# A change to a kernel

A Trainium2 kernel in raw Bass. Each change is traced through the code before it is run; then its result is given, and at the end why.

## The inputs

From the reference program:

~~~python
D_MODEL = 1024
BATCH = 1
SEQ = 1024
DEPTH = 2
DEC_BATCH = 8
DEC_SEQ = 4
PAST_LEN = 1024
PAGE_SIZE = 128
N_SELF = DEPTH // 2
MLSTM_HEADS = 8
MLSTM_DK = D_MODEL // 16
MLSTM_DV = D_MODEL // 8
MLSTM_CHUNK = 128
SB_HEADS = 16
SB_HEAD_DIM = D_MODEL // SB_HEADS
SB_BLOCK = 128
SB_BIAS_INIT = -6.0
D_FF = 4 * D_MODEL
EPS = 1e-6
kernel_name = 'yoco_mlstm_stickbreak_step'
_drawn_inputs = setup_inputs
def setup_inputs(seed: int = 0) -> dict:
    key = jax.random.key(seed)
    ks = jax.random.split(key, 24)
    f32 = jnp.float32
    n_pages = PAST_LEN // PAGE_SIZE
    n_used = DEC_BATCH * n_pages
    n_phys = n_used + (n_used + 3) // 4
    n_cross = DEPTH - N_SELF
    in_a = 2 * MLSTM_HEADS * MLSTM_DK + 2 * MLSTM_HEADS * MLSTM_DV + 2 * MLSTM_HEADS
    sbw = SB_HEADS * SB_HEAD_DIM
    def nrm(k, shape, scale=1.0):
        return jax.random.normal(k, shape, f32) * scale
    def gain(k, shape):
        return 1.0 + 0.02 * jax.random.normal(k, shape, f32)
    page_table = jax.random.permutation(ks[7], n_phys)[:n_used].reshape(DEC_BATCH, n_pages).astype(jnp.int32)
    return {
        'x_prompt': nrm(ks[0], (BATCH, SEQ, D_MODEL)),
        'x_sample': nrm(ks[1], (DEC_BATCH, DEC_SEQ, D_MODEL)),
        'state_c': nrm(ks[2], (N_SELF, DEC_BATCH, MLSTM_HEADS, MLSTM_DK, MLSTM_DV), 0.1),
        'state_n': nrm(ks[3], (N_SELF, DEC_BATCH, MLSTM_HEADS, MLSTM_DK), 0.1),
        'state_m': nrm(ks[4], (N_SELF, DEC_BATCH, MLSTM_HEADS)),
        'cache_k': nrm(ks[5], (n_phys, PAGE_SIZE, SB_HEADS, SB_HEAD_DIM)),
        'cache_v': nrm(ks[6], (n_phys, PAGE_SIZE, SB_HEADS, SB_HEAD_DIM)),
        'page_table': page_table,
        'norm_mix': gain(ks[8], (DEPTH, D_MODEL)),
        'norm_mlp': gain(ks[9], (DEPTH, D_MODEL)),
        'w_in_a': nrm(ks[10], (N_SELF, D_MODEL, in_a), D_MODEL ** -0.5),
        'b_i': nrm(ks[11], (N_SELF, MLSTM_HEADS), 0.1),
        'b_f': 3.0 + 3.0 * jax.random.uniform(ks[12], (N_SELF, MLSTM_HEADS), f32),
        'head_norm_a': gain(ks[13], (N_SELF, MLSTM_HEADS, MLSTM_DV)),
        'w_out_a': nrm(ks[14], (N_SELF, MLSTM_HEADS * MLSTM_DV, D_MODEL), (MLSTM_HEADS * MLSTM_DV) ** -0.5),
        'norm_kv': gain(ks[15], (D_MODEL,)),
        'w_kv': nrm(ks[16], (D_MODEL, 2 * sbw), D_MODEL ** -0.5),
        'w_q_b': nrm(ks[17], (n_cross, D_MODEL, sbw), D_MODEL ** -0.5),
        'w_out_b': nrm(ks[18], (n_cross, sbw, D_MODEL), sbw ** -0.5),
        'sb_bias': SB_BIAS_INIT + 0.5 * jax.random.normal(ks[22], (n_cross, SB_HEADS), f32),
        'w_up': nrm(ks[19], (DEPTH, D_MODEL, D_FF), D_MODEL ** -0.5),
        'w_down': nrm(ks[20], (DEPTH, D_FF, D_MODEL), D_FF ** -0.5),
        'norm_final': gain(ks[21], (D_MODEL,)),
    }
def setup_inputs(seed=0):
    import zlib
    import numpy as np
    out = dict(_drawn_inputs(seed))
    spreads = {}
    factors = {'head_norm_a': 5.031,
     'norm_kv': 8.189,
     'norm_final': 7.521,
     'cache_k': 3.092,
     'norm_mlp': 3.968}
    for name, (base, spread) in spreads.items():
        noise = np.random.default_rng([zlib.crc32(name.encode()), seed]).standard_normal(out[name].shape)
        drawn = base * np.exp(spread * noise) if base else spread * noise
        out[name] = __import__('jax').numpy.asarray(drawn.astype(out[name].dtype))
    for name, factor in factors.items():
        out[name] = (out[name] * factor).astype(out[name].dtype)
    return out
~~~

## The kernel

This version passes the check below. Parts that the changes do not touch are left out, as marked.

~~~python
from contextlib import ExitStack
import concourse.bass as bass
from concourse import mybir
ALU = mybir.AluOpType
ACT = mybir.ActivationFunctionType
AX = mybir.AxisListType
F32 = mybir.dt.float32
F32R = mybir.dt.float32r
BF16 = mybir.dt.bfloat16
I32 = mybir.dt.int32
P = 128
D = 1024
KT = D // P
# ... lines 14 to 28 left out
SG, ROWS = 4, 32
# ... lines 30 to 39 left out
    def sem(self, name):
        self.sems.append(self.nc.alloc_semaphore(name=f"p{self.number}_{name}"))
        return self.sems[-1]
# ... lines 43 to 46 left out
        self.eng, self.sem, self.n, self.base = eng, sem, 0, 0
# ... lines 48 to 56 left out
def weight_sems(sem):
    w = Fields()
    w.loaded = [sem("w_loaded0"), sem("w_loaded1")]
# ... lines 60 to 62 left out
def weight_turns(eng, stages, panel):
    n = tiles = before = 0
    for turns, panels in stages:
        per, per_tiles = len(panels), sum(x[1] for x in panels)
        assert per % 2 == 0 or (turns == 1 and panels is stages[-1][1])
        def turn(i, last, n0=n, t0=tiles, panels=panels, per=per, per_tiles=per_tiles):
            done = 0
            for j, (src, k, *gain) in enumerate(panels):
# ... lines 71 to 74 left out
        before = panels[-1][1]
        if turns > 1:
            with eng.Fori(1, turns) as i:
                turn(i, before)
        n, tiles = n + per * turns, tiles + per_tiles * turns
def load_panel(sp, m, w, slot, ap):
    sp.dma_start(m.wraw[slot][:, :].rearrange("p (k j) -> p k j", j=ap.shape[-1]), ap).then_inc(w.loaded[slot], 16)
# ... lines 82 to 94 left out
def split_panel(pool, m, w, n, slot, gain, clear=None):
    pool.sem_inc(w.pool_passed, 1)
    if gain is not None:
        wv = m.wraw[slot][:, :].rearrange("p (k j) -> p k j", k=KT)
        pool.tensor_tensor(wv, wv, gain[:, :].unsqueeze(2).broadcast_to([P, KT, P]), ALU.mult).then_inc(w.gained, 1)
        pool.wait_ge(w.gained, n + 1)
        pool.sem_inc(w.pool_passed, 1)
    pool.tensor_copy(m.whi[slot][:, :], m.wraw[slot][:, :]).then_inc(w.hi, 1)
    pool.wait_ge(w.hi, n + 1)
    if clear is not None:
        clear()
    pool.tensor_tensor(m.wlo[slot][:, :], m.wraw[slot][:, :], f32(m.whi[slot][:, :]), ALU.subtract)\
        .then_inc(w.split, 1)
def weight_splits(pool, m, w, stages, clear=lambda i, src: None):
    def panel(i, n, in_slot, slot, tiles, src, gain=None):
        if not isinstance(n, int) or n >= 2:
            pool.wait_ge(w.loaded[slot], (in_slot + 1) * 16)
            pool.wait_ge(w.tile_ready, tiles)
            split_panel(pool, m, w, n, slot, gain, lambda: clear(i, src))
    weight_turns(pool, stages, panel)
class Head:
    def __init__(self, own, panels):
        self.w, self.s, self.spilled, self.panels = weight_sems(own.sem), norm_sems(own.sem), own.sem("h_spilled"), panels
def head_loads(sp, m, head, w=None, panels=0):
    for slot, (ap, _) in enumerate(head.panels):
        if w is not None:
            sp.wait_ge(w.split, panels - (panels + slot + 1) % 2)
        load_panel(sp, m, head.w, slot, ap)
def head_splits(pool, m, head, w=None, tiles=(0, 0)):
    for slot, (_, gain) in enumerate(head.panels):
        pool.wait_ge(head.w.loaded[slot], 16)
        if w is not None:
            pool.wait_ge(w.tile_ready, tiles[slot])
        split_panel(pool, m, head.w, slot, slot, gain)
def dense_tile(pe, whi, wlo, nk, off, xhi, xlo, t, bank):
    width = 1024 // nk
    last = None
# ... lines 132 to 136 left out
        last = pe.matmul(bank[:, 0:TW], wl, xh, start=False, stop=(k == nk - 1))
    return last
def dense_panel(pe, m, w, n, slot, before, x_ready=None):
# ... lines 140 to 145 left out
def dense_first(pe, m, w, n, slot, before, x, between=None, at=KT // 2, bank0=0):
    pe.wait_ge(w.split, n + 1)
    for k in range(KT):
        if k == at and between is not None:
# ... lines 150 to 169 left out
def norm_act_hi(act, m, s, h, gain):
    for k in range(KT):
        act.activation(m.xhi[:, k, :], h[:, k, :], ACT.Copy, scale=1.0 if gain is None else gain[:, k:k + 1])\
# ... lines 173 to 202 left out
def norm_act_rs(act, m, s, bank0=3):
    for t in range(NT):
        act.wait_ge(s.sum, t + 1)
        act.activation(m.rs[:, t * TW:(t + 1) * TW], m.bank[bank0 + t][:, 0:TW], ACT.Ln, bias=m.eps[:, 0:1],
                       scale=1.0 / D).then_inc(s.ln, 1)
    act.wait_ge(s.ln, NT)
    act.activation(m.rs[:, :], m.rs[:, :], ACT.Exp, scale=-0.5).then_inc(s.rs, 1)
def start(nc, m, own):
    AT_DVE = 3
    TO = [3, 6, NB]
    with ExitStack() as c:
# ... lines 214 to 228 left out
        def _(sp):
            for b in range(NB):
# ... lines 231 to 233 left out
                if b == TO[0] - 1:
                    load_panel(sp, m, w, 0, m.heads[0].panels[0][0])
            load_panel(sp, m, w, 1, m.heads[0].panels[1][0])
# ... lines 237 to 256 left out
        def _(pool):
# ... lines 258 to 277 left out
            def split(slot):
                pool.wait_ge(w.loaded[slot], 16)
                split_panel(pool, m, w, slot, slot, None)
# ... lines 281 to 287 left out
            for j in range(SG):
                rows = slice(j * ROWS, (j + 1) * ROWS)
                v = m.new_mask[rows, :, :].rearrange("r g (b s) -> r g b s", b=SB)
# ... lines 291 to 352 left out
        def _(act):
# ... lines 354 to 359 left out
            def high(t):
# ... lines 361 to 364 left out
                for k in range(KT):
                    act.activation(m.xhi[:, k, ts], m.h[:, k, ts], ACT.Copy, scale=m.g_mix[0][:, k:k + 1]).then_inc(s.hi, 1)
# ... lines 367 to 413 left out
def final(nc, m, own):
    SLOTS = 3
    with ExitStack() as c:
        rows = [own.tensor(f"y_rows{i}", [P, D]) for i in range(SLOTS)]
# ... lines 418 to 435 left out
        def _(act):
            def rms(b):
                n = blocks_of(b)[1]
                act.wait_ge(summed, b + 1)
                act.activation(rs[0:n, b:b + 1], part[0:n, b, 0:1], ACT.Ln, bias=m.eps[0:n, 0:1], scale=1.0 / D).then_inc(ln, 1)
                act.wait_ge(ln, b + 1)
                act.activation(rs[0:n, b:b + 1], rs[0:n, b:b + 1], ACT.Exp, scale=-0.5).then_inc(rs_ready, 1)
# ... lines 443 to 453 left out
        def _(dve):
            dve.wait_ge(gain_in, 16)
            def scale(b):
# ... lines 457 to 460 left out
                for half in range(2):
                    cols = slice(512 * half, 512 * half + 512)
                    dve.scalar_tensor_tensor(out=rows[b % SLOTS][0:n, cols], in0=m.bank[(2 * b + half) % 8][0:n, :],
                                             scalar=rs[0:n, b:b + 1], in1=gain[0:n, cols], op0=ALU.mult, op1=ALU.mult)\
                        .then_inc(scaled, 1)
            for b in range(NB):
# ... lines 467 to 469 left out
                if b:
                    scale(b - 1)
            scale(NB - 1)
        @block.sync
        def _(sp):
            sp.dma_start(gain[:, :], m.d["norm_final"].rearrange("(o f) -> o f", o=1).broadcast_to([P, D])).then_inc(gain_in, 16)
            for b in range(NB):
# ... lines 477 to 479 left out
                sp.dma_start(dst, rows[b % SLOTS][0:n, :]).then_inc(stored[b % SLOTS], 16)
            for i in range(SLOTS):
                sp.wait_ge(stored[i], 16 * len(range(i, NB, SLOTS)))
def mixer_a(nc, m, own):
# ... lines 484 to 496 left out
    PANELS = [(0, x) for x in range(4)] + [x for stage in PANELS_AT for x in stage]
# ... lines 498 to 528 left out
    TURN_NO = {x: i for i, x in enumerate(TURNS)}
# ... lines 530 to 538 left out
    with ExitStack() as c:
# ... lines 540 to 563 left out
        filled = own.sem("fills")
        spilled, gathered = m.heads[0].spilled, own.sem("pages_gathered")
        chain, achain, picked = own.sem("dve_step"), own.sem("act_step"), own.sem("gates_picked")
# ... lines 567 to 583 left out
        panels = [(lambda i: last128, NT)] + [panel_in(*x) for x in PANELS]
        stages = [(1, panels)]
        TILES = sum(x[1] for x in panels)
# ... lines 587 to 601 left out
        def _(sp):
# ... lines 603 to 607 left out
            for slot in (1, 0):
                sp.wait_ge(w.split, len(panels) - slot)
                load_panel(sp, m, m.heads[1].w, slot, m.heads[1].panels[slot][0])
            sp.wait_ge(gathered, 16 * SB * NPG)
        @block.gpsimd
        def _(pool):
            pool.memset(pick[:, :], 0.0).then_inc(filled, 1)
            pool.wait_ge(filled, 1)
            pool.affine_select(out=pick[:, 0:HA], in_=pick[:, 0:HA], compare_op=ALU.not_equal, fill=1.0, base=-112,
                               pattern=[[-1, HA]], channel_multiplier=1).then_inc(filled, 1)
            pool.affine_select(out=pick[:, 32:40], in_=pick[:, 32:40], compare_op=ALU.not_equal, fill=1.0, base=-120,
                               pattern=[[-1, HA]], channel_multiplier=1).then_inc(filled, 1)
            pool.memset(stack[:, :], 0.0).then_inc(filled, 1)
            pool.memset(reset[:, :], 1.0).then_inc(filled, 1)
            pool.memset(tokg[:, :, :], 1.0).then_inc(filled, 1)
            pool.memset(vtok[:, :, :, :], 1.0).then_inc(filled, 1)
            pool.memset(qsel[:, :], 0.0).then_inc(filled, 1)
            pool.memset(ss[:, :, :], 1.0).then_inc(filled, 1)
            pool.wait_ge(filled, 9)
            pool.memset(reset[:, 0:SEQ].rearrange("h (c t) -> h c t", t=P)[:, :, 0:1], 0.0).then_inc(filled, 1)
            pool.memset(reset[:, SEQ:T].rearrange("h (b t) -> h b t", t=ST)[:, :, 0:1], 0.0).then_inc(filled, 1)
            pool.wait_ge(filled, 11)
            weight_splits(pool, m, w, stages)
            for i, slot in enumerate((1, 0)):
                pool.wait_ge(m.heads[1].w.loaded[slot], 16)
                pool.wait_ge(w.tile_ready, TILES - NT * slot)
                split_panel(pool, m, m.heads[1].w, i, slot, None)
        @block.tensor
        def _(pe):
            def third(tau, part):
# ... lines 638 to 644 left out
                for kk in range(*THIRDS[part]):
                    wh, wl = m.whi[n % 2][:, kk * P:(kk + 1) * P], m.wlo[n % 2][:, kk * P:(kk + 1) * P]
                    xh, xl = m.xhi[:, kk, t * TW:(t + 1) * TW], m.xlo[:, kk, t * TW:(t + 1) * TW]
                    pe.matmul(bank[:, 0:TW], wh, xh, start=(kk == 0), stop=False)
                    pe.matmul(bank[:, 0:TW], wh, xl, start=False, stop=False)
                    last = pe.matmul(bank[:, 0:TW], wl, xh, start=False, stop=(kk == KT - 1))
                if part == len(THIRDS) - 1:
                    last.then_inc(w.tile_ready, 1)
            def turn(x):
                no = TURN_NO[x]
                if no >= 2:
                    pe.wait_ge(turn_read_dve if BY_DVE[no - 2] else turn_read, READS_BEFORE[TURNS[no - 2]] + 1)
                bank = m.bank[5 + no % 2]
# ... lines 658 to 750 left out
            pe.wait_ge(filled, 3)
# ... lines 752 to 789 left out
        def _(act):
# ... lines 791 to 807 left out
            act.activation(stack[64:64 + HA, :], mt, ACT.Exp, scale=-1.0).then_inc(stack_act, 1)
# ... lines 809 to 846 left out
            def rows(x):
# ... lines 848 to 890 left out
            def inverse_rms(p):
                act.wait_ge(ss_ready, p + 1)
                act.activation(ss[:, :, :], ss[:, :, :], ACT.Ln, bias=m.eps[:, 0:1], scale=1.0 / DV).then_inc(r_ready, 1)
                act.wait_ge(r_ready, 2 * p + 1)
                act.activation(ss[:, :, :], ss[:, :, :], ACT.Exp, scale=-0.5).then_inc(r_ready, 1)
            for p in range(HP + 1):
# ... lines 897 to 899 left out
                for i, (x, _) in enumerate(PLANS[p]):
                    if x[0] == "u":
                        decay(x)
                    elif x[0] in ("k", "v"):
                        rows(x)
# ... lines 905 to 910 left out
                    if i == 1 and p == HP:
                        output_gates(HP - 1)
                        act.wait_ge(turn_read_dve, READS_BEFORE["out", 0, (1, 2)] + 1)
                        for y in range(HIGHS):
                            act.activation(m.xhi[:, early_place(y), :], m.h[:, y, :], ACT.Copy).then_inc(achain, 1)
# ... lines 916 to 934 left out
        def _(dve):
            step = Pipe(dve, chain)
# ... lines 937 to 965 left out
            dve.wait_ge(filled, 11)
# ... lines 967 to 1099 left out
            def gate_out(x):
                _, p, (h2, g) = x
                b0, nb = GROUPS[g]
                dve.wait_ge(turned, TURN_NO[x] + 1)
                dve.wait_ge(o_ready, 2 * p + h2 + 1)
                t0, n = (b0 * P, nb * P) if b0 < NC else (SEQ, NS)
                gate = m.h[:, 2 * p + h2, t0:t0 + n]
                dve.scalar_tensor_tensor(out=gate, in0=m.bank[5 + TURN_NO[x] % 2][:, 0:n], scalar=ghead[:, 2 * p + h2:2 * p + h2 + 1],
                                         in1=gate, op0=ALU.mult, op1=ALU.mult).then_inc(turn_read_dve, 1)
            for p in range(HP + 1):
                if 0 < p < HP:
                    denominators(p - 1)
                    sums(p - 1)
                for i, (x, fill) in enumerate(PLANS[p]):
                    if x[0] == "wsp":
                        weigh_queries(p, x[2])
                    elif x[0] == "scores":
                        if x[2] == 0:
                            weigh_keys(p)
                        weigh_scores(p, x[2])
                    elif x[0] == "dc":
                        add_states(p, x[2])
                    elif x[0] == "dcs":
                        add_states_sample(p, x[2])
                    elif x[0] == "out":
                        gate_out(x)
                    done = [tau_of(p, t) for t, part in fill if part == len(THIRDS) - 1]
                    if p == HP - 1 and i == len(PLANS[p]) - 1:
                        assert len(done) == 3
                        denominators(p)
                        read_out(done[0])
                        sums(p)
                        read_out(done[1])
                        scale_heads(p)
                        read_out(done[2])
                    else:
                        for tau in done:
                            read_out(tau)
                    if i == 4 and 0 < p < HP:
                        scale_heads(p - 1)
def mixer_b(nc, m, own):
    PAIRS = HB // 2
    GROUPS = [(0, 4), (4, 4), (8, 1)]
    SLOTS, RING = NC, 8
    PB, PAGES = 8, 2
    HALF = NPG // 2
    TILE_AT = [7, 6, 5, 4, 3, 2, 1, 0]
    CHUNKS = [[(512, (t + 1) * P), (0, 512)] if t >= 4 else [(0, (t + 1) * P)] for t in TILE_AT]
    CHUNK0 = [sum(len(x) for x in CHUNKS[:n]) for n in range(SLOTS + 1)]
# ... lines 1149 to 1158 stand in the diff
    TILES = 3 * NT
    assert sum(THIRDS_AT) == TILES * len(THIRDS)
    EARLY, LAST = -2, SLOTS * PAIRS + 1
    OUT_FROM, OUT_K = SLOTS * (PAIRS - 1) + 5, PAIRS - 1
    HALVES_AT = {OUT_FROM - 1: range(0, 2), OUT_FROM: range(2, 5), OUT_FROM + 1: range(5, OUT_K)}
    OUT_LAST_TILE = {SLOTS * PAIRS - 1: range(0, 3), SLOTS * PAIRS: range(3, OUT_K)}
    def at(table, s, default=None):
        out = []
        for back in (-1, 0, 1):
            p, n = s // SLOTS - back, s % SLOTS + back * SLOTS
            if 0 <= p < PAIRS and n in table:
                out.append((p, table[n]))
        return out
    def turns_of(s):
        p, n = divmod(s, SLOTS)
        rows = [(kind, q, y) for q, kind in at(ROWS_AT, s) for y in range(3)]
        rows += [("new", q, g) for q, g in at(NEW_AT, s)]
        pages = [("page", p, (g, half, j)) for p, (g, half) in at(KEYS_AT, s) for j in range(SG)]
        last = s - PACK_AFTER
        packs = []
        if 0 <= last < SLOTS * PAIRS:
            p, n = divmod(last, SLOTS)
            packs = [("pack", p, (n, c)) for c in range(len(PACKS[n]))]
        sat = [("sat", p, (g, x)) for p, g in at(SAT_AT, s) for x in range(3)]
        out = []
        for i in range(max(len(pages), len(packs))):
            out += pages[i:i + 1] + packs[i:i + 1]
        return rows + out + sat + [("ys", p, g) for p, g in at(YS_AT, s)]
    OUT_SKIP = sum(len(turns_of(s)) for s in range(OUT_FROM, LAST)) - OUT_K
    TURNS = [x for s in range(EARLY, LAST) for x in turns_of(s)]
    TURN_NO = {x: i for i, x in enumerate(TURNS)}
    with ExitStack() as c:
        sb = own.tensor
        q, k = [sb(f"q{i}", [P, T]) for i in range(2)], [sb(f"k{i}", [P, T]) for i in range(2)]
        vst = sb("v_next", [P, T])
        krow, vrow = sb("k_rows", [P, NB, P]), [sb(f"v_rows{i}", [P, NB, P]) for i in range(2)]
        a = [sb(f"weights{i}", [P, 512]) for i in range(RING)]
        aT = [sb(f"weights_t{i}", [P, 512]) for i in range(2)]
        sticks = [m.sq[i] for i in range(2)]
        a_s, omb_s = sb("weights_sample", [P, T]), m.acc
        asT = sb("weights_sample_t", [P, NB, P])
        pages = [sb(f"pages{i}", [P, PAGES, P]) for i in range(PB)]
        kpT = [sb(f"page_keys_t{i}", [P, 512]) for i in range(SG)]
        qd = sb("q_sample", [P, SB, ROWS])
        ys = sb("y_sample_rows", [P, P])
        bias, nbias = m.bias, sb("minus_bias", [P, HB])
        sbias, nsbias = m.sbias, sb("minus_bias_sample", [P, PAIRS])
        w, s = m.heads[2].w, m.heads[2].s
        spilled = m.heads[2].spilled
        after = m.heads[3]
        y_hi, y_x = own.sem("y_hi_ready"), own.sem("y_split")
        filled, chain = own.sem("fills"), own.sem("dve_step")
        turned, turn_read = own.sem("turned"), own.sem("turn_read")
        stored_v, stored_k = own.sem("v_rows_stored"), own.sem("k_rows_stored")
        z_ready, gates_ready, scanned, a_ready = own.sem("z_ready"), own.sem("gates_ready"), own.sem("scanned"), own.sem("weights_ready")
        pv_ready, y_ok = own.sem("pv_ready"), own.sem("y_tile")
        page_in, v_used = [own.sem(f"pages_in{i}") for i in range(PB)], own.sem("value_pages_used")
        qd_ready, zs_done, gates_s = own.sem("q_sample_ready"), own.sem("zs_by_seq"), own.sem("gates_s_ready")
        scanned_s, as_ready = own.sem("scanned_s"), own.sem("weights_s_ready")
        pvs_done, ys_read, ys_ok = own.sem("pvs_by_seq"), own.sem("ys_rows_ready"), own.sem("ys_tile")
        wq_v = m.d["w_q_b"][0].rearrange("(k p) (m j) -> m p k j", p=P, j=P)
        wkv_v = m.d["w_kv"].rearrange("(k p) (m j) -> m p k j", p=P, j=P)
        panels = []
        for pp in range(PAIRS):
            panels += [(lambda i, pp=pp: wq_v[pp], NT, m.g_mix[1]),
                       (lambda i, pp=pp: wkv_v[pp], NT, m.g_kv),
                       (lambda i, pp=pp: wkv_v[pp + 8], NT, m.g_kv)]
        kp_d, vp_d = (x[0].rearrange("(c p) (q h) e -> q p c (h e)", p=P, h=2) for x in (m.d["k_prompt"], m.d["v_prompt"]))
        ks_d, vs_d = (x.rearrange("b t (q h) e -> q (b t) (h e)", h=2) for x in (m.d["k_sample"], m.d["v_sample"]))
        ck_d, cv_d = (x.rearrange("(b g) s (q h) e -> q b s g (h e)", b=2 * SB, h=2) for x in (m.k_pages, m.v_pages))
        block = c.enter_context(nc.Block())
        def hr(h2):
            return slice(h2 * DH, (h2 + 1) * DH)
        def quad(j):
            return slice(j * ROWS, (j + 1) * ROWS)
        QUARTERS = NPG // PAGES
        LOADS = 2 * SB * QUARTERS
        def load_of(l):
            p, x = divmod(l, LOADS)
            g, x = divmod(x, LOADS // 2)
            kind, x = divmod(x, LOADS // 4)
            if kind == 0:
                half, x = divmod(x, 2 * SG)
                j, part = divmod(x, 2)
                return p, "keys", g, 2 * half + part, j
            quarter, j = divmod(x, SG)
            return p, "values", g, quarter, j
        def load_no(p, kind, g, quarter, j):
            at_ = 8 * (quarter // 2) + 2 * j + quarter % 2 if kind == "keys" else LOADS // 4 + quarter * SG + j
            return p * LOADS + g * (LOADS // 2) + at_
        def unit_no(p, n, x, h2):
            return 2 * (p * CHUNK0[SLOTS] + CHUNK0[n] + x) + h2
        UNITS = [(p, n, x, h2) for p in range(PAIRS) for n in range(SLOTS) for x in range(len(CHUNKS[n])) for h2 in range(2)]
        def a_block(p, n, kb, h2):
            x = 0 if len(CHUNKS[n]) == 1 or kb >= 4 else 1
            c0 = CHUNKS[n][x][0]
            return a[unit_no(p, n, x, h2) % RING][:, kb * P - c0:(kb + 1) * P - c0]
        @block.sync
        def _(eng):
            def weights(n):
                if n >= 2:
                    eng.wait_ge(w.split, n - 1)
                eng.dma_start(m.wraw[n % 2][:, :].rearrange("p (k j) -> p k j", j=P), panels[n][0](0))\
                    .then_inc(w.loaded[n % 2], 16)
            for n in range(2, 4):
                weights(n)
            def load_page(l):
                p, kind, g, quarter, j = load_of(l)
                if l >= PB:
                    pu, was, gu, qu, ju = load_of(l - PB)
                    if was == "keys":
                        eng.wait_ge(turned, TURN_NO["page", pu, (gu, qu // 2, ju)] + 1)
                    else:
                        eng.wait_ge(v_used, (pu * 2 + gu) * QUARTERS + qu + 1)
                half = 1 - quarter // 2 if kind == "keys" else quarter // 2
                src = (ck_d if kind == "keys" else cv_d)[p, 2 * (SG * g + j) + half]
                part = quarter % 2 * PAGES
                eng.dma_start(pages[l % PB][:, :, :], src[:, part:part + PAGES, :]).then_inc(page_in[l % PB], 16)
            loads = 0
            for l in range(PB):
                load_page(l)
                loads += 1
            for slot in range(EARLY, LAST):
                for p, n in at(WEIGHTS_AT, slot):
                    if 3 * p + n < len(panels):
                        weights(3 * p + n)
                if slot == OUT_FROM - 2:
                    head_loads(eng, m, after, w, 3 * PAIRS)
                used = len(at(KEYS_AT, slot)) * 2 * SG + len(at(VALUES_AT, slot)) * SG * QUARTERS
                for _ in range(used):
                    if loads < PAIRS * LOADS:
                        load_page(loads)
                        loads += 1
                for p, kind in at(STORES_AT, slot):
                    rows, prompt, sample, stored = (vrow[p % 2], vp_d, vs_d, stored_v) if kind == "values" else (krow, kp_d, ks_d, stored_k)
                    eng.wait_ge(turn_read, TURN_NO[kind, p, 2] + 1)
                    if p:
                        eng.wait_ge(stored, 32 * p)
                    eng.dma_start(prompt[p], rows[:, 0:NC, :]).then_inc(stored, 16)
                    eng.dma_start(sample[p], rows[0:NS, NC, :]).then_inc(stored, 16)
            eng.wait_ge(stored_v, 32 * PAIRS)
            eng.wait_ge(stored_k, 32 * PAIRS)
            eng.wait_ge(spilled, 16 * KT)
        @block.gpsimd
        def _(pool):
            pool.memset(qd[:, :, :], 0.0).then_inc(filled, 1)
            for n in range(2, len(panels)):
                pool.wait_ge(w.loaded[n % 2], (n // 2 + 1) * 16)
                pool.wait_ge(w.tile_ready, (n - 1) * NT)
                if n % 3 == 1:
                    pool.wait_ge(a_ready, unit_no(n // 3 - 1, 2, 0, 0))
                split_panel(pool, m, w, n, n % 2, panels[n][2])
            def split_out(slot):
                pool.wait_ge(after.w.loaded[slot], 16)
                split_panel(pool, m, after.w, slot, slot, None)
            pool.wait_ge(a_ready, unit_no(PAIRS - 1, 4, 0, 0))
            for slot in range(2):
                split_out(slot)
        @block.tensor
        def _(pe):
            def third(p, d):
                tile, part = divmod(d, len(THIRDS))
                tau = (p + 1) * TILES + tile
                n, t = tau // NT, tau % NT
                bank = m.bank[tau % 2]
                if part == 0:
                    pe.wait_ge(w.split, n + 1)
                    pe.wait_ge(w.tile_free[0], tau - 1)
                for kk in range(*THIRDS[part]):
                    wh, wl = m.whi[n % 2][:, kk * P:(kk + 1) * P], m.wlo[n % 2][:, kk * P:(kk + 1) * P]
                    xh, xl = m.xhi[:, kk, t * TW:(t + 1) * TW], m.xlo[:, kk, t * TW:(t + 1) * TW]
                    pe.matmul(bank[:, 0:TW], wh, xh, start=(kk == 0), stop=False)
                    pe.matmul(bank[:, 0:TW], wh, xl, start=False, stop=False)
                    last = pe.matmul(bank[:, 0:TW], wl, xh, start=False, stop=(kk == KT - 1))
                if part == len(THIRDS) - 1:
                    last.then_inc(w.tile_ready, 1)
            def z(p, n, x):
                c0, c1 = CHUNKS[n][x]
                tile, u = TILE_AT[n], unit_no(p, n, x, 0)
                if n == 0 and x == 0:
                    pe.wait_ge(w.tile_free[0], p * TILES + 2 * NT)
                if u:
                    pe.wait_ge(gates_ready, u)
                for h2 in range(2):
                    last = pe.matmul(m.bank[3 + h2][:, 0:c1 - c0], q[p % 2][hr(h2), tile * P:(tile + 1) * P], k[p % 2][hr(h2), c0:c1],
                                     start=True, stop=True, skip_group_check=True)
                if x == 0:
                    for h2 in range(2):
                        last = pe.matmul(m.bank[3 + h2][:, c1 - c0 - P:c1 - c0], m.identb[:, :], m.strict[:, :], start=False,
                                         stop=True, skip_group_check=True)
                last.then_inc(z_ready, 1)
            def turn(x):
                no = TURN_NO[x]
                if no >= 2:
                    pe.wait_ge(turn_read, no - 1)
                bank = m.bank[5 + no % 2]
                kind, p, e = x
                if kind in ("values", "keys"):
                    b0, nb = GROUPS[e]
                    if kind == "values" and e == 0:
                        pe.wait_ge(w.tile_free[0], (p + 1) * TILES)
                    src = vst if kind == "values" else k[p % 2]
                    for j in range(nb):
                        t0, n = blocks_of(b0 + j)
                        last = pe.transpose(bank[0:n, j * P:(j + 1) * P], src[:, t0:t0 + n], m.ident[:, :])
                elif kind == "page":
                    g, half, j = e
                    for part in range(2):
                        l = load_no(p, "keys", g, 2 * half + part, j)
# ... lines 1368 to 1402 left out
            def follow(y):
# ... lines 1404 to 1418 left out
                elif kind == "pack":
                    n, x = e
                    c, blocks = PACKS[n][x]
                    no = p * PACK0[SLOTS] + PACK0[n] + x
# ... lines 1423 to 1425 left out
                    for i in range(blocks):
                        kb = 2 * c + i
                        for h2 in range(2):
                            col = (2 * i + h2) * P
                            last = pe.matmul(m.bank[7][hr(h2), 0:P], vrow[p % 2][:, kb, hr(h2)], aT[no % 2][:, col:col + P],
                                             start=(x == 0 and i == 0), stop=(c == 0 and i == blocks - 1), skip_group_check=True)
                    last.then_inc(pv_ready, 1)
            def values(p, g, quarter):
# ... lines 1434 to 1436 left out
                for j in range(SG):
                    l = load_no(p, "values", g, quarter, j)
                    pe.wait_ge(page_in[l % PB], 16 * (l // PB + 1))
                for i in range(PAGES):
                    for j in range(SG):
                        l = load_no(p, "values", g, quarter, j)
# ... lines 1443 to 1466 left out
            def turns(slot, fill, d):
                p, n = divmod(slot, SLOTS)
                outs = sum(len(turns_of(x)) for x in range(OUT_FROM, slot)) - OUT_SKIP
                quarters = [(q, g, x) for q, g in at(VALUES_AT, slot) for x in range(QUARTERS - 1)]
# ... lines 1471 to 1475 left out
                for i, y in enumerate(turns_of(slot)):
# ... lines 1477 to 1486 left out
                    for x in VALUES_AFTER.get(i, ()):
                        if x < len(quarters):
                            values(*quarters[x])
                    if i == LAST_AFTER:
                        for q, g in at(LAST_VALUES_AT, slot):
                            values(q, g, QUARTERS - 1)
# ... lines 1493 to 1502 left out
                assert len(turns_of(slot)) > LAST_AFTER or not at(LAST_VALUES_AT, slot)
                placed = sum(len(x) for i, x in VALUES_AFTER.items() if i < len(turns_of(slot)))
                for y in quarters[placed:]:
                    values(*y)
            for e in range(NT, TILES):
# ... lines 1508 to 1513 left out
                if e == 2 * NT - 1:
                    turns(EARLY, 0, 0)
            turns(EARLY + 1, 0, 0)
            for slot in range(LAST):
                p, n = divmod(slot, SLOTS)
                turns(slot, THIRDS_AT[n] if p < PAIRS - 1 else 0, sum(THIRDS_AT[:n]))
        @block.scalar
        def _(act):
            def gates(p, n, x, h2):
# ... lines 1523 to 1533 left out
                act.activation(sticks[h2][:, c0 + skip - 1:c1 - 1], zb[:, skip:c1 - c0], ACT.Sigmoid,
                               bias=nbias[:, head:head + 1], scale=-1.0).then_inc(gates_ready, 1)
            def gates_sample(p, g, x):
# ... lines 1537 to 1539 left out
                act.activation(omb_s[:, cols], m.bank[2][:, :], ACT.Sigmoid, bias=nsbias[:, p:p + 1], scale=-1.0).then_inc(gates_s, 1)
            def read_turn(y):
# ... lines 1542 to 1544 left out
                if kind in ("values", "keys"):
                    b0, nb = GROUPS[e]
                    n = P if e < 2 else NS
                    if kind == "values":
                        if e == 0 and p >= 2:
                            act.wait_ge(pv_ready, (p - 1) * PACK0[SLOTS])
                            act.wait_ge(pvs_done, (p - 1) * 2)
                            act.wait_ge(stored_v, 32 * (p - 1))
                        dst = vrow[p % 2]
                    else:
                        if e == 0 and p:
                            act.wait_ge(stored_k, 32 * p)
                        dst = krow
                    src = bank[0:n, :].rearrange("p (j e) -> p j e", e=P)[:, 0:nb, :]
                    act.copy(dst[0:n, b0:b0 + nb, :], src).then_inc(turn_read, 1)
                elif kind == "page":
                    g, half, j = e
                    if j == 0 and (p or g or half):
                        act.wait_ge(zs_done, p * 4 + g * 2 + half)
                    act.copy(kpT[j][:, :], bank[:, :]).then_inc(turn_read, 1)
                elif kind == "new":
                    if p or e:
                        pu, gu = (p, 0) if e else (p - 1, 1)
                        act.wait_ge(turned, TURN_NO["sat", pu, (gu, 2)] + 1)
                        act.wait_ge(as_ready, 2 * (p * 2 + e))
                    act.activation(a_s[:, SEQ:T], bank[:, 0:NS], ACT.Sigmoid, bias=sbias[:, p:p + 1])
                    act.activation(omb_s[:, SEQ:T], bank[:, 0:NS], ACT.Sigmoid, bias=nsbias[:, p:p + 1], scale=-1.0)\
                        .then_inc(turn_read, 1)
                elif kind == "pack":
                    n, c = e
                    no, width = p * PACK0[SLOTS] + PACK0[n] + c, PACKS[n][c][1] * 2 * P
                    if no >= 2:
                        act.wait_ge(pv_ready, no - 1)
                    act.copy(aT[no % 2][:, 0:width], bank[:, 0:width]).then_inc(turn_read, 1)
                elif kind == "sat":
                    g, part = e
                    if part == 0 and (p or g):
                        act.wait_ge(pvs_done, p * 2 + g)
                    if part < 2:
                        act.copy(asT[:, 4 * part:4 * part + 4, :], bank[:, :].rearrange("p (j e) -> p j e", e=P))\
                            .then_inc(turn_read, 1)
                    else:
                        act.copy(asT[0:NS, NC, :], bank[0:NS, 0:P]).then_inc(turn_read, 1)
                else:
                    for h2 in range(2):
                        dst = m.h[hr(h2), p, SEQ + SG * ST * e:SEQ + SG * ST * (e + 1)].rearrange("p (j t) -> p j t", t=ST)
                        src = bank[hr(h2), 0:P].rearrange("p (j r) -> p j r", j=SG)[:, :, 0:2 * ST]
                        ins = act.copy(dst, src.rearrange("p j (t h) -> p j t h", h=2)[:, :, :, h2])
                    ins.then_inc(turn_read, 1)
            def rows_sample(p, g):
                act.wait_ge(pvs_done, p * 2 + g + 1)
                if p or g:
                    pu, gu = (p, 0) if g else (p - 1, 1)
                    act.wait_ge(turned, TURN_NO["ys", pu, gu] + 1)
                act.copy(ys[:, :], m.bank[2][:, 0:P]).then_inc(ys_read, 1)
            def y_high(head):
                if head == 0:
                    act.wait_ge(w.tile_ready, TILES * PAIRS)
                act.wait_ge(y_ok, (head + 1) * SLOTS)
                act.activation(m.xhi[:, early_place(head), :], m.h[:, head, :], ACT.Copy).then_inc(y_hi, 1)
            for slot in range(EARLY, LAST):
                p, n = divmod(slot, SLOTS)
                turns = turns_of(slot)
                tiles = 0 <= p < PAIRS
                lower = tiles and len(CHUNKS[n]) > 1
                due = [(x, h2) for x in range(len(CHUNKS[n])) for h2 in range(2)] if tiles else []
                if due:
                    gates(p, n, *due.pop(0))
                for i, y in enumerate(turns):
                    read_turn(y)
                    if due and (due[0][0] == 0 or i):
                        gates(p, n, *due.pop(0))
                    if i == LAST_AFTER + 1 - (turns[LAST_AFTER + 1:][:1] in [[("ys", q, g)] for q, g in at(LAST_VALUES_AT, slot)]):
                        for q, g in at(LAST_VALUES_AT, slot):
                            rows_sample(q, g)
                    if i >= 2 and turns[i - 2][0] == "page" and turns[i - 2][2][2] == SG - 1:
                        gates_sample(turns[i - 2][1], *turns[i - 2][2][:2])
                if slot == EARLY:
                    act.wait_ge(chain, 2)
                for y in turns[-2:]:
                    if y[0] == "page" and y[2][2] == SG - 1:
                        gates_sample(y[1], *y[2][:2])
                for x, h2 in due:
                    gates(p, n, x, h2)
                for done in HALVES_AT.get(slot, ()):
                    y_high(done)
        @block.vector
        def _(dve):
            dve.wait_ge(spilled, 16 * KT)
            dve.wait_ge(s.rs, 1)
            def read_out(tau, bank):
                p, e = divmod(tau, TILES)
                j, t = divmod(e, NT)
                ts = slice(t * TW, (t + 1) * TW)
                dve.wait_ge(w.tile_ready, tau + 1)
                if j == 0:
                    ins = dve.scalar_tensor_tensor(out=q[p % 2][:, ts], in0=bank[:, 0:TW], scalar=DH ** -0.5,
                                                   in1=m.rs[:, ts], op0=ALU.mult, op1=ALU.mult)
                else:
                    if j == 2 and t == 0 and p:
                        dve.wait_ge(turned, TURN_NO["values", p - 1, 2] + 1)
                    ins = dve.tensor_tensor(k[p % 2][:, ts] if j == 1 else vst[:, ts], bank[:, 0:TW], m.rs[:, ts], ALU.mult)
                ins.then_inc(w.tile_free[0], 1)
            def sample_queries(p):
                dve.wait_ge(w.tile_free[0], p * TILES + NT)
                if p:
                    dve.wait_ge(zs_done, p * 4)
                    dve.wait_ge(turned, TURN_NO["new", p - 1, 1] + 1)
                for h2 in range(2):
                    dst = qd[hr(h2), :, 0:2 * ST].rearrange("p b (t h) -> p b t h", h=2)[:, :, :, h2]
                    dve.tensor_copy(dst, q[p % 2][hr(h2), SEQ:T].rearrange("p (b t) -> p b t", t=ST)).then_inc(qd_ready, 1)
            def chain_of(p, n, x):
                c0, c1 = CHUNKS[n][x]
                u = unit_no(p, n, x, 0)
                lo, hi = max(c0 - 1, 0), c1 - 1
                for h2 in range(2):
                    stick = sticks[h2][:, lo:hi][:, ::-1]
                    dve.wait_ge(gates_ready, u + h2 + 1)
                    dve.tensor_tensor_scan(stick, stick, m.zero[:, 0:1].broadcast_to([P, hi - lo]),
                                           sticks[h2][:, hi:hi + 1] if x else 1.0, ALU.mult, ALU.add).then_inc(scanned, 1)
                top = c1 if x else c1 - 1
                for h2 in range(2):
                    dve.wait_ge(scanned, u + h2 + 1)
                    at_ = a[(u + h2) % RING][:, 0:top - c0]
                    dve.tensor_tensor(at_, at_, sticks[h2][:, c0:top], ALU.mult).then_inc(a_ready, 1)
            def chain_sample(p, g, part):
                c0, c1 = ((512, T), (0, 512))[part]
                one_less = omb_s[:, c0:c1][:, ::-1]
                dve.wait_ge(gates_s, p * 4 + g * 2 + part + 1)
                if part == 0:
                    dve.wait_ge(turn_read, TURN_NO["new", p, g] + 1)
                dve.tensor_tensor_scan(one_less, one_less, m.zero[:, 0:1].broadcast_to([P, c1 - c0]),
                                       omb_s[:, c1:c1 + 1] if part else 1.0, ALU.mult, ALU.add).then_inc(scanned_s, 1)
                dve.wait_ge(scanned_s, 2 * (p * 2 + g) + part + 1)
                top = c1 if part else T - 1
                dve.tensor_tensor(a_s[:, c0:top], a_s[:, c0:top], omb_s[:, c0 + 1:top + 1], ALU.mult).then_inc(as_ready, 1)
# ... lines 1681 to 1684 left out
            for tau in range(TILES):
                read_out(tau, m.bank[5 + tau if tau < NT else tau % 2])
                if tau == NT - 1:
                    dve.wait_ge(filled, 1)
                    sample_queries(0)
                if tau == NT + 1:
                    dve.tensor_scalar(nbias[:, :], bias[:, :], -1.0, None, ALU.mult).then_inc(chain, 1)
                    dve.tensor_scalar(nsbias[:, :], sbias[:, :], -1.0, None, ALU.mult).then_inc(chain, 1)
            chain_sample(0, 0, 0)
            for slot in range(LAST + 1):
# ... lines 1695 to 1698 left out
                for pc, g in at(SUMS_AT, slot):
# ... lines 1700 to 1712 left out
                for pc, g in at(LATER_AT, slot):
                    chain_sample(pc, g, 0)
                for pq, _ in at(QUERIES_AT, slot):
# ... lines 1716 to 1721 left out
def out_and_mlp(nc, m, own, w_out, w_up, w_down, gain, gather, head, after, norm_after, begun):
    with ExitStack() as c:
# ... lines 1724 to 1772 left out
        def _(pe):
# ... lines 1774 to 1824 left out
            if norm_after:
# ... lines 1826 to 1829 left out
                dense_first(pe, m, after.w, 0, 0, 0, after.s.x, between=sums, at=KT - 2, bank0=5)
        @block.scalar
        def _(act):
            def x_high(k):
                if k >= HALF:
                    act.wait_ge(w.tile_ready, TILES_OUT)
                act.activation(m.xhi[:, k, :], m.h[:, k, :], ACT.Copy, scale=gain[:, k:k + 1]).then_inc(s.hi, 1)
            for k in y_order[made:]:
                act.activation(yhi[k], m.h[:, k, :], ACT.Copy).then_inc(y_hi, 1)
# ... lines 1839 to 1867 left out
            if norm_after:
                turn(CH - 1)
                for k in range(KT):
                    for t in range(NT):
                        act.wait_ge(w.tile_free[t], USES_OUT + (CH - 1) * USES_C + UT + k + 1)
                    act.activation(m.xhi[:, k, :], m.h[:, k, :], ACT.Copy).then_inc(after.s.hi, 1)
# ... lines 1874 to 1939 left out
def program(nc, d):
    with ExitStack() as c:
# ... lines 1942 to 1947 left out
        m.wraw = [sb(f"w_raw{i}", [P, D]) for i in range(2)]
# ... lines 1949 to 1987 left out
        m.heads = [Head(own, panels) for own, panels in zip(owners, first_panels)]
# ... lines 1989 to 2013 left out
~~~

## The check

Each version is built for the chip and then run in the instruction-level simulator with its race detector on. The run must end, and the outputs must be finite and agree with the reference within bounds. A version can fail by a data race, a semaphore race, a deadlock, NaN or inf, wrong values, a read of memory that it has not written, or a refusal by the build. The simulator fills memory that was never written with NaN and refuses most reads of bytes that still belong to an earlier tile.

## Change 1, to the kernel above

~~~diff
--- before.py
+++ after.py
@@ -1149,10 +1149,10 @@
     PACKS = [[(c, min(2, t + 1 - 2 * c)) for c in range(t // 2, -1, -1)] for t in TILE_AT]
     PACK0 = [sum(len(x) for x in PACKS[:n]) for n in range(SLOTS + 1)]
     PACK_AFTER, ROWS_AT = 1, {0: "values", 5: "keys"}
-    KEYS_AT, NEW_AT = {-2: (0, 0), -1: (0, 1), 2: (1, 0), 3: (1, 1)}, {-2: 0, 2: 1}
-    QUERIES_AT, LATER_AT, SUMS_AT, SAT_AT, VALUES_AT, YS_AT = {-3: 0}, {-1: 0, 3: 1}, {0: 0, 4: 1}, {0: 0, 4: 1}, {1: 0, 5: 1}, {2: 0, 6: 1}
+    KEYS_AT, NEW_AT = {-2: (0, 0), -1: (0, 1), 3: (1, 0), 4: (1, 1)}, {-2: 0, 3: 1}
+    QUERIES_AT, LATER_AT, SUMS_AT, SAT_AT, VALUES_AT, YS_AT = {-3: 0}, {-1: 0, 4: 1}, {0: 0, 5: 1}, {0: 0, 5: 1}, {1: 0, 6: 1}, {2: 0, 7: 1}
     VALUES_AFTER = {0: [0, 1], 3: [2]}
-    LAST_VALUES_AT, LAST_AFTER = {2: 0, 6: 1}, 1
+    LAST_VALUES_AT, LAST_AFTER = {2: 0, 7: 1}, 1
     WEIGHTS_AT, STORES_AT = {0: 4, 1: 5, 4: 6}, {2: "values", 6: "keys"}
     THIRDS_AT = [4, 2, 2, 2, 4, 4, 4, 5]
     THIRDS = [(0, 3), (3, 6), (6, 8)]
~~~

### Trace

1. The diff, in order.
- `KEYS_AT`, `NEW_AT`: group 1's page-key turns go from slots 2, 3 to 3, 4, and its "new" turn from 2 to 3. These touch `pages`, `kpT`, turn banks 5/6, bank 2 and `a_s`.
- `LATER_AT`, `SUMS_AT`, `SAT_AT`, `VALUES_AT`, `YS_AT`: group 1 goes to 4, 5, 5, 6, 7. These touch `omb_s`, `asT`, bank 2, `ys`, `v_used` and `pvs_done`.
- `LAST_VALUES_AT`: group 1 goes from 6 to 7.
- Group 0's entries stay, including the next pair's keys at -2 and -1.

2. Slot arithmetic. `at` with `back=-1` gives pair p+1 an entry of -2 at slot 8p+6. With `SLOTS` = 8, real slot 6 holds pair 1's keys (0, 0) and real slot 7 its keys (0, 1). Under the change, slot 6 also holds pair 0's group 1 values, and slot 7 that group's last quarter. Before, those values stood in slot 5 and the last quarter in slot 6.

3. First trips. Slot -2 has new and pages for group 0, and slot -1 more pages. Slot 0 has sat, slot 1 three value quarters, and slot 2 the last quarter and ys. Group 1's first page turn now comes at slot 3, after group 0's last quarter. This half of the schedule gains distance, and nothing in it waits forwards.

4. `a_s` and `asT`. Does the "new" turn of pair 1 at slot 6 still follow pair 0's group 1 "sat"? It waits for `turned` of `TURN_NO["sat", 0, (1, 2)] + 1`. That turn is now in slot 5, earlier in `TURNS`. The wait is backwards and can be met.

5. The page ring. `PB = 8`, `QUARTERS` = 8/2 = 4, `LOADS` = 2·8·4 = 64. Per pair and group, `load_of` orders 16 key loads, then 16 value loads. For pair 0, group 1, values are loads 48 to 63: quarter 2 is 56 to 59, quarter 3 is 60 to 63. Pair 1's first keys are loads 64 onwards.
`load_page(64)` has l - PB = 56, which is ("values", 1, quarter 2, 0). It therefore runs `eng.wait_ge(v_used, (0 * 2 + 1) * 4 + 2 + 1)`, that is 7. Load 68 reuses the buffer of load 60 and needs 8.

6. Is `v_used` = 7 reached before PE needs load 64? In slot 6, `turns_of(6)` starts with no rows entry (`ROWS_AT` has 0 and 5 only), then ("new", 1, 0) at i = 0, then ("page", 1, (0, 0, 0)) at i = 1. For slot 6 `quarters` lists x = 0, 1, 2 of pair 0, group 1. `VALUES_AFTER = {0: [0, 1], 3: [2]}` issues quarters 0 and 1 after i = 0, and quarter 2 only after i = 3.
So `v_used` stands at no more than 6 when PE arrives at the page turn of i = 1. That turn reads loads `load_no(1, "keys", 0, 0, 0)` = 64 and 65. The line waiting for them is left out (1368 onwards), but a transpose of DMA-filled pages needs a `page_in` wait such as the one printed in `values`: `pe.wait_ge(page_in[l % PB], 16 * (l // PB + 1))`.

7. Does the cycle close? PE, in program order, stands at page turn i = 1 for load 64. The sync queue stands at `wait_ge(v_used, 7)`. The increment to 7 belongs to quarter 2, later on the same PE queue. Matmuls start and complete in program order, so PE cannot skip ahead. Had quarter 2 been earlier, j = 2 of the same slot needs load 68 and `v_used` 8, from quarter 3, now in slot 7. The cycle therefore closes a second time. No other engine is seen to advance `v_used`.

8. The old placement for contrast. Quarters 0 to 2 ran in slot 5, so `v_used` was 7 before slot 6 began. The last quarter followed i = 1 of slot 6, before page j = 1 or j = 2. All refills were backwards.

9. Bank 2. `gates_sample` reads `m.bank[2][:, :]` and `rows_sample` reads `m.bank[2][:, 0:P]`, so key scores and value sums share the bank. With values and next-pair scores both in slot 6, scores would land inside an open accumulation, or a `ys_read` wait would look forwards. Lines 1404 to 1418 and 1434 to 1436 are left out, so which is unseen; PE is already stopped before the first pair-1 scores.

10. Last trip. Pair 7's group 1 has ys at slot 63, inside `LAST` = 65, and no next keys. It is never reached.

11. Weighing. The ring cycle at slot 6 is certain on every schedule, given that PE waits for its pages. The bank 2 overlap lies behind it. The forecast is a deadlock between PE and the sync queue, with a small remainder for the detector reporting something else first.

Verdict before the run: it deadlocks (chance of passing: 3 in 100).

### Result

The version deadlocked.

~~~text
DeadlockException: Deadlock detected!
simulate(): machine quiescent with 31 timeline(s) still parked — deadlock:
  core 0 I-10760: parked on SemWait { wait: SyncWait { sync_type: semaphore, id: 137, ant_name: Some("pw2_w_loaded1"), wait_mode: sem_ge_imm, wait_value: Some(64), wait_reg: None }, receive_overhead_ns: 8 }
  core 0 I-11760: parked on SemWait { wait: SyncWait { sync_type: semaphore, id: 186, ant_name: Some("p4_pages_in0"), wait_mode: sem_ge_imm, wait_value: Some(144), wait_reg: None }, receive_overhead_ns: 29 }
  core 0 I-17655: parked on SemWait { wait: SyncWait { sync_type: semaphore, id: 176, ant_name: Some("p4_turned"), wait_mode: sem_ge_imm, wait_value: Some(49), wait_reg: None }, receive_overhead_ns: 4 }
  core 0 I-19752: parked on SemWait { wait: SyncWait { sync_type: semap
~~~

## Trying a fix

Steps 5 to 7 found it: `p4_pages_in0` waiting for 144 is load 64, since 16 * (64 // 8 + 1) = 144. The cut message omits the sync line. Group 0 must move one slot later too; `LAST_AFTER` must be 0 because slot 63 has `ys` at index 1.

~~~diff
--- before.py
+++ after.py
@@ -1150,8 +1150,8 @@
     PACK0 = [sum(len(x) for x in PACKS[:n]) for n in range(SLOTS + 1)]
     PACK_AFTER, ROWS_AT = 1, {0: "values", 5: "keys"}
-    KEYS_AT, NEW_AT = {-2: (0, 0), -1: (0, 1), 3: (1, 0), 4: (1, 1)}, {-2: 0, 3: 1}
-    QUERIES_AT, LATER_AT, SUMS_AT, SAT_AT, VALUES_AT, YS_AT = {-3: 0}, {-1: 0, 4: 1}, {0: 0, 5: 1}, {0: 0, 5: 1}, {1: 0, 6: 1}, {2: 0, 7: 1}
+    KEYS_AT, NEW_AT = {-1: (0, 0), 0: (0, 1), 3: (1, 0), 4: (1, 1)}, {-1: 0, 3: 1}
+    QUERIES_AT, LATER_AT, SUMS_AT, SAT_AT, VALUES_AT, YS_AT = {-3: 0}, {0: 0, 4: 1}, {1: 0, 5: 1}, {1: 0, 5: 1}, {2: 0, 6: 1}, {3: 0, 7: 1}
     VALUES_AFTER = {0: [0, 1], 3: [2]}
-    LAST_VALUES_AT, LAST_AFTER = {2: 0, 7: 1}, 1
+    LAST_VALUES_AT, LAST_AFTER = {3: 0, 7: 1}, 0
     WEIGHTS_AT, STORES_AT = {0: 4, 1: 5, 4: 6}, {2: "values", 6: "keys"}
     THIRDS_AT = [4, 2, 2, 2, 4, 4, 4, 5]
@@ -1159,8 +1159,8 @@
     TILES = 3 * NT
     assert sum(THIRDS_AT) == TILES * len(THIRDS)
-    EARLY, LAST = -2, SLOTS * PAIRS + 1
+    EARLY, LAST = -1, SLOTS * PAIRS + 1
     OUT_FROM, OUT_K = SLOTS * (PAIRS - 1) + 5, PAIRS - 1
     HALVES_AT = {OUT_FROM - 1: range(0, 2), OUT_FROM: range(2, 5), OUT_FROM + 1: range(5, OUT_K)}
-    OUT_LAST_TILE = {SLOTS * PAIRS - 1: range(0, 3), SLOTS * PAIRS: range(3, OUT_K)}
+    OUT_LAST_TILE = {SLOTS * PAIRS: range(0, OUT_K)}
     def at(table, s, default=None):
         out = []
@@ -1514,5 +1514,4 @@
                 if e == 2 * NT - 1:
                     turns(EARLY, 0, 0)
-            turns(EARLY + 1, 0, 0)
             for slot in range(LAST):
                 p, n = divmod(slot, SLOTS)
@@ -1691,5 +1690,4 @@
                     dve.tensor_scalar(nbias[:, :], bias[:, :], -1.0, None, ALU.mult).then_inc(chain, 1)
                     dve.tensor_scalar(nsbias[:, :], sbias[:, :], -1.0, None, ALU.mult).then_inc(chain, 1)
-            chain_sample(0, 0, 0)
             for slot in range(LAST + 1):
                 p, n = divmod(slot, SLOTS)
~~~

Both groups now keep the passing version's distances: quarter 2 ends in slot 6, quarter 3 follows the first turn of slot 7, and load 64 is needed only after that. In slot 63 the last quarter and `rows_sample` precede the `ys` turn. The prologue loses one slot, and the first `chain_sample` comes from `LATER_AT`. The left-out lines that place fills and the last output tile are the main risk. Chance of passing: 57 in 100.

The patched version passed the check.

The run confirms that the four hunks together pass the check; none was tested alone, and the patched version was not run on a chip. It cures the fault: load 64 is now needed after quarters 2 and 3. It gives up keeping group 0 in place, and with it the wider gap between the groups. "Both groups now keep the passing version's distances" is false of `QUERIES_AT`, still at -3, and of the last quarter, which now follows the first turn of its slot instead of the second. "Group 0 must move one slot later too" is more than was shown, since no other cure was tried. The `OUT_LAST_TILE` edit rests on a guess at left-out lines.

## Why change 1 failed

The deciding rule is the code's own: program order on each queue plus the `v_used` wait in `load_page`. A refill may wait only for a release that PE issues before it needs the refilled page. Before the change, quarters 0 to 2 in slot 5 kept that order. The Trainium skill's page "Debugging Trainium Hangs" names unsatisfiable semaphore waits as a cause of hangs, so a chip would hang as well.

The trace in hindsight. The forecast was right, and steps 5 to 7 decided it. Step 6 inferred the `page_in` wait of a page turn from the one in `values`; the 144 in the message confirms it. Step 6 also took one `v_used` increment per quarter from the wait formula; the increment itself is not printed.

Counting turns gives 47 before slot 6, so the page turn is number 48 counted from 0, and `p4_turned` >= 49 is its reader, likely Activation. `pw2_w_loaded1` >= 64 is Pool at panel 7, which sync would load in slot 8.

Step 7's second closing, load 68 needing count 8, was not reached in the run. Step 9's bank 2 overlap rested on left-out lines and a guess; the run stopped before it. Step 10 missed a further fault of the change. Slot 63 has only two turns, a pack and `ys`, and with `LAST_AFTER` = 1 the Activation loop calls `rows_sample` at i = 2, so pair 7's group 1 would never be copied to `ys`. The patched version takes pair 1's keys out of slot 6, so only the last value quarter of pair 0's group 1 shares a slot with them, slot 7, and it comes before their first page turn.

To carry over. When a schedule table moves a group's turns in a ring-buffered kernel, find every load that reuses a buffer whose use has moved, and check that the instruction releasing the buffer does not depend on the load's consumer, through a wait or through queue order. Where both are on one queue, the release must come first.
